# A change to a kernel

A Trainium2 kernel in raw Bass. Each change is traced through the code before it is run; then its result is given, and at the end why.

## The inputs

From the reference program:

~~~python
D_MODEL = 1024
BATCH = 1
SEQ = 256
DEPTH = 1
D_CONV = D_MODEL
CONV_WIDTH = 31
N_HEADS = 8
HEAD_DIM = 64
V_DIM = 2 * HEAD_DIM
ROT_DIM = HEAD_DIM // 4
ROPE_THETA = 500000.0
Q_BLOCK = 128
QK_W = N_HEADS * 2 * HEAD_DIM
V_W = N_HEADS * V_DIM
N_EXPERTS = 32
TOP_K = 4
D_FF = D_MODEL
SWIGLU_ALPHA = 1.702
SWIGLU_LIMIT = 7.0
EPS = 1e-6
IN_COLS = 2 * D_CONV + 2 * QK_W + V_W + 2 * D_MODEL
kernel_name = 'hybrid_conformer_diffattn_moe_block'
_drawn_inputs = setup_inputs
def setup_inputs(seed: int = 0) -> dict:
    key = jax.random.key(seed)
    ks = jax.random.split(key, 32)
    f32 = jnp.float32
    L = DEPTH
    def nrm(k, shape, scale):
        return jax.random.normal(k, shape, f32) * scale
    return {
        'x': nrm(ks[0], (BATCH, SEQ, D_MODEL), 1.0),
        'c': nrm(ks[1], (BATCH, D_MODEL), 1.0),
        'positions': (jnp.arange(SEQ, dtype=jnp.int32)[None, :]
                      + jax.random.randint(ks[2], (BATCH, 1), 0, 1024, dtype=jnp.int32)),
        'w_ada': nrm(ks[3], (L, D_MODEL, 6 * D_MODEL), 0.5 * D_MODEL ** -0.5),
        'b_ada': nrm(ks[4], (L, 6 * D_MODEL), 0.02),
        'norm1_g': 1.0 + nrm(ks[5], (L, D_MODEL), 0.1),
        'w_in': nrm(ks[6], (L, D_MODEL, IN_COLS), D_MODEL ** -0.5),
        'conv_w': nrm(ks[7], (L, CONV_WIDTH, D_CONV), CONV_WIDTH ** -0.5),
        'conv_b': nrm(ks[8], (L, D_CONV), 0.02),
        'conv_ln_g': 1.0 + nrm(ks[9], (L, D_CONV), 0.1),
        'conv_ln_b': nrm(ks[10], (L, D_CONV), 0.02),
        'w_conv_out': nrm(ks[11], (L, D_CONV, D_MODEL), D_CONV ** -0.5),
        'b_conv_out': nrm(ks[12], (L, D_MODEL), 0.02),
        'q_norm_g': 1.0 + nrm(ks[13], (L, HEAD_DIM), 0.1),
        'k_norm_g': 1.0 + nrm(ks[14], (L, HEAD_DIM), 0.1),
        'lambda_q1': nrm(ks[15], (L, HEAD_DIM), 0.1),
        'lambda_k1': nrm(ks[16], (L, HEAD_DIM), 0.1),
        'lambda_q2': nrm(ks[17], (L, HEAD_DIM), 0.1),
        'lambda_k2': nrm(ks[18], (L, HEAD_DIM), 0.1),
        'subln_g': 1.0 + nrm(ks[19], (L, V_DIM), 0.1),
        'w_attn_out': nrm(ks[20], (L, V_W, D_MODEL), V_W ** -0.5),
        'b_gate': nrm(ks[21], (L, 2 * D_MODEL), 0.02),
        'w_o': nrm(ks[22], (L, D_MODEL, D_MODEL), D_MODEL ** -0.5),
        'norm2_g': 1.0 + nrm(ks[23], (L, D_MODEL), 0.1),
        'w_router': nrm(ks[24], (L, D_MODEL, N_EXPERTS), D_MODEL ** -0.5),
        'b_router': nrm(ks[25], (L, N_EXPERTS), 0.01),
        'w_up': nrm(ks[26], (L, N_EXPERTS, D_MODEL, 2 * D_FF), D_MODEL ** -0.5),
        'b_up': nrm(ks[27], (L, N_EXPERTS, 2 * D_FF), 0.02),
        'w_down': nrm(ks[28], (L, N_EXPERTS, D_FF, D_MODEL), D_FF ** -0.5),
        'b_down': nrm(ks[29], (L, N_EXPERTS, D_MODEL), 0.02),
    }
def setup_inputs(seed=0):
    import zlib
    import numpy as np
    out = dict(_drawn_inputs(seed))
    spreads = {}
    factors = {'conv_b': 6.231,
     'conv_ln_g': 3.539,
     'conv_ln_b': 8.0,
     'b_conv_out': 6.887,
     'q_norm_g': 4.637,
     'k_norm_g': 5.349,
     'lambda_q1': 6.327,
     'lambda_k1': 8.0,
     'lambda_q2': 6.476,
     'lambda_k2': 8.0,
     'subln_g': 2.964,
     'b_gate': 8.0,
     'b_router': 4.571,
     'b_up': 8.0,
     'b_down': 8.0}
    for name, (base, spread) in spreads.items():
        noise = np.random.default_rng([zlib.crc32(name.encode()), seed]).standard_normal(out[name].shape)
        drawn = base * np.exp(spread * noise) if base else spread * noise
        out[name] = __import__('jax').numpy.asarray(drawn.astype(out[name].dtype))
    for name, factor in factors.items():
        out[name] = (out[name] * factor).astype(out[name].dtype)
    return out
~~~

## The kernel

This version passes the check below. Parts that the changes do not touch are left out, as marked.

~~~python
import math
from contextlib import ExitStack
import concourse.bass as bass
from concourse import mybir
F32 = mybir.dt.float32
BF16 = mybir.dt.bfloat16
I32 = mybir.dt.int32
U32 = mybir.dt.uint32
ALU = mybir.AluOpType
ACT = mybir.ActivationFunctionType
AX = mybir.AxisListType.X
P = 128
T = 256
TT = T // P
D = 1024
KD = D // P
NB = 512
HEADS = 8
HD = 64
VD = 128
ROT = 16
HALF = ROT // 2
THETA = 500000.0
TAPS = 31
PAD = TAPS - 1
EXPERTS = 32
TOPK = 4
SLOTS = 32
UCOLS = 64
GROUPS = P // SLOTS
# ... lines 31 to 38 left out
BLOCKF = KD * NB
RING = 6
NSLOT = 11
GATE_SLOT, VALUE_SLOT, HEAD_SLOT, CONV_SLOT, SMALL_SLOT = 6, 7, 8, 9, 10
# ... lines 43 to 51 left out
def build(nc, x, c, positions, w_ada, b_ada, norm1_g, w_in, conv_w, conv_b, conv_ln_g, conv_ln_b,
# ... lines 53 to 55 left out
    with ctx:
        def sb(name, shape, dt=F32):
            return ctx.enter_context(nc.sbuf_tensor(name, shape, dt))
        def sem(name):
            return ctx.enter_context(nc.semaphore(name))
        W = sb("weights", [P, NSLOT * BLOCKF])
        def slot(i, a=0, b=BLOCKF):
            return W[:, BLOCKF * i + a:BLOCKF * i + b]
        x_tok = sb("x_tok", [P, TT, D])
# ... lines 65 to 68 left out
        unit_ends = sb("unit_ends", [1, EXPERTS], I32)
# ... lines 70 to 72 left out
        qkT = slot(HEAD_SLOT).rearrange("p (a h t) -> p a h t", a=2, h=HEADS)
# ... lines 74 to 76 left out
        def small(shape, dt=F32):
# ... lines 78 to 80 left out
            flat = W[0:shape[0], BLOCKF * SMALL_SLOT + carved:BLOCKF * SMALL_SLOT + carved + width]
            carved += width
            assert carved <= BLOCKF
            flat = flat if dt == F32 else flat.bitcast(dt)
# ... lines 85 to 115 left out
        combT = area_q[0:EXPERTS, 512:512 + T]
# ... lines 117 to 127 left out
        place_s = area_k[:, 448:448 + P].rearrange("p (g s) -> p g s", g=GROUPS)
        sel = area_k[0:3 * EXPERTS, 576:576 + SLOTS // 2].bitcast(BF16)
# ... lines 130 to 139 left out
        ebias = late[0:3 * EXPERTS, :].bitcast(BF16)
# ... lines 141 to 161 left out
        h_bias = small([P, TT])
# ... lines 163 to 173 left out
        eps = small([P, 1])
# ... lines 175 to 190 left out
        iota_s = small([P, GROUPS, SLOTS])
# ... lines 192 to 194 left out
        PS = [ctx.enter_context(nc.psum_tensor(f"bank{i}", [P, NB], F32)) for i in range(8)]
        UP, GX, DOWN, TR = PS[0], PS[1], PS[2], PS[3]
        Y = [[PS[4], PS[5]], [PS[6], PS[7]]]
        blk_full = [sem(f"blk_full{i}") for i in range(RING)]
        w_full = [sem(f"w_full{i}") for i in range(NSLOT)]
        chunk_used = [sem(f"chunk{j}_used") for j in range(CHUNKS)]
        in_c, in_x, in_rows, in_cols, in_small, in_bias, in_moe, in_eb, in_rows2 = (
            sem(n) for n in ("in_c", "in_x", "in_rows", "in_cols", "in_small", "in_bias", "in_moe",
                             "in_eb", "in_rows2"))
# ... lines 204 to 209 stand in the diff
                             "lo_full", "lo_free"))
        xn_ready, h1T_low, h1T_high = (sem(n) for n in ("xn_ready", "h1T_low", "h1T_high"))
        bank_full = [sem(f"bank_full{i}") for i in range(4)]
        bank_free = [sem(f"bank_free{i}") for i in range(4)]
        glu_sig, qk_ready, rope_ready, rope_arg = (sem(n) for n in ("glu_sig", "qk_ready", "rope_ready", "rope_arg"))
        act_step, dve_step, x_ssq = sem("act_step"), sem("dve_step"), sem("x_ssq")
        sc_full, s_max, exp_done, pa_ready, o_ready = (
            sem(n) for n in ("sc_full", "s_max", "exp_done", "pa_ready", "o_ready"))
        on_ready, lam_arg = (
            sem(n) for n in ("on_ready", "lam_arg"))
        conv_done, csq_ready, ln_ready, sw_sig, swish_ready = (
            sem(n) for n in ("conv_done", "csq_ready", "ln_ready", "sw_sig", "swish_ready"))
        gate_ready, mixed, h_sq, h_rms, ws_ready, b2_done, pos0_ready = (
            sem(n) for n in ("gate_ready", "mixed", "h_sq", "h_rms", "ws_ready", "b2_done", "pos0_ready"))
        lg_ready, tw_ready, routed_ready, comb_ready, m_ready, oh_ready, units_ready = (
            sem(n) for n in ("lg_ready", "tw_ready", "routed_ready", "comb_ready", "m_ready",
                             "oh_ready", "units_ready"))
        mod_ready, ebias_ready, conv_sum = (sem(n) for n in ("mod_ready", "ebias_ready", "conv_sum"))
        pick_ready, pickw_ready, sel_ready, gathered, xs_ready, xt_done, xm_ready, cmb_ready = (
            sem(n) for n in ("pick_ready", "pickw_ready", "sel_ready", "gathered", "xs_ready", "xt_done", "xm_ready", "cmb_ready"))
        glu_ready, sg_ready, act_ready, t_done, actT_ready, oe_ready, combined = (
            sem(n) for n in ("glu_ready", "sg_ready", "act_ready", "t_done", "actT_ready", "oe_ready", "combined"))
        UP_DONE, DOWN_DONE = chunk_used[3], chunk_used[5]
        out_left, out_right, stored, u_step = sem("out_left"), sem("out_right"), sem("stored"), sem("u_step")
# ... lines 234 to 237 left out
        FIRST_ADA, FIRST_CONV = (0, 2, 3, 5), (1, 4)
# ... lines 239 to 263 left out
        def first_ada(i, m):
            n, col = FIRST_ADA[i], D * m + T * i
# ... lines 266 to 272 left out
        def used_by(n, use):
            used[n] = (bank_full[use % 4], use // 4 + 1)
# ... lines 275 to 278 left out
        def wslot(e, j):
            return slot(SLOT_ORDER[chunk_slot(e, j)])
        def up_chunk(e, g):
# ... lines 282 to 290 stand in the diff
            if h:
                order += [("aT", h - 1), ("o", h - 1)]
            if h == MEAN_AT:
                order += [("mean", 0)]
            if h == VAR_AT:
                order += [("var", 0)]
# ... lines 297 to 303 stand in the diff
        V_USE = [use_of["v", i] for i in range(4)]
        QKT_USE = use_of["qkT", 0]
        ADA_USE = [use_of["ada", 0], use_of["ada", 1]]
        YC_USE = [use_of["y_conv", i] for i in range(4)]
        OT_USE = use_of["oT", 0]
        YA_USE = use_of["y_attn", 0]
# ... lines 310 to 317 stand in the diff
            return use_of["gate", h]
        def aT_use(h):
            return use_of["aT", h]
        def o_use(h):
            return use_of["o", h]
# ... lines 323 to 340 left out
        def bank(use):
            return PS[use % 4]
        def conv_bank(k):
            return PS[4 + k] if k < 4 else bank(CONV_USE + k)
        def full(eng, use):
            eng.wait_ge(bank_full[use % 4], use // 4 + 1)
        def freed(eng, use):
            eng.wait_ge(bank_free[use % 4], use // 4 + 1)
        def fill(pe, use):
            if use >= 4:
                pe.wait_ge(bank_free[use % 4], use // 4)
        block = ctx.enter_context(nc.Block())
        @block.sync
        def _(sp):
            sp.dma_start(cT[:], c.rearrange("b (p k) -> p (b k)", k=KD)).then_inc(in_c, 16)
            sp.dma_start(x_tok[:], x[0].rearrange("(t p) d -> p t d", p=P)).then_inc(in_x, 16)
            for i in range(4):
                for m in range(2):
                    n, dst, src = first_ada(i, m)
                    sp.dma_start(dst, src).then_inc(blk_full[place(n)], 16)
                for h in range(2):
                    src = w_in[0, T * i:T * i + T, D * h:D * h + NB].rearrange("(k p) n -> p k n", p=P)
                    sp.dma_start(first_conv(i)[:, :, h, :], src).then_inc(conv_in[i], 16)
                if i == 0:
                    sp.wait_ge(zeroed, 1)
                    for m in range(2):
                        rows = b_ada[0, D * m:D * m + D].rearrange("(i j c) -> j i c", i=4, j=2)
                        dst = ada_bias[64 * m:64 * m + 64:32, 0, :].rearrange("j (i c) -> j i c", i=4)
                        sp.dma_start(dst, rows).then_inc(in_rows, 16)
            for n, src in enumerate(blocks):
                if n < RING:
                    continue
                sp.wait_ge(*used[n - RING])
                dst = blk(n, src.shape[1])
                for half in range(parts_of(n)):
                    pair = parts_of(n) == 2
                    sp.dma_start(dst[:, :, T * half:T * half + T] if pair else dst,
                                 src[:, :, half, :] if pair else src).then_inc(blk_full[place(n)], 16)
            def load_chunk(e, j):
                if j < 4:
# ... lines 381 to 388 stand in the diff
            full(sp, OT_USE + 3)
            load_chunk(0, 1)
            sp.wait_ge(*used[COUT0 + 1])
            load_chunk(0, 2)
            sp.wait_ge(ebias_ready, 3 * PARTS)
            load_chunk(0, 3)
            for i in range(2):
                sp.wait_ge(*used[AOUT0 + i])
                load_chunk(0, 4 + i)
            full(sp, YA_USE + 3)
            load_chunk(1, 0)
            sp.wait_ge(mixed, 4)
            load_chunk(1, 1)
# ... lines 402 to 408 stand in the diff
                for j in range(CHUNKS):
                    n = CHUNKS * e + j + NSLOT
                    if n < CHUNKS * EXPERTS:
# ... lines 412 to 421 stand in the diff
            g = nc.gpsimd
            n = 0
            def step(ins):
                nonlocal n
                n += 1
                ins.then_inc(made, 1)
                pool.wait_ge(made, n)
            step(g.memset(ones[:], 1.0))
            step(g.affine_select(out=ident[:], in_=ones[:], pattern=[[-1, P]], base=0, channel_multiplier=1,
                                 compare_op=ALU.is_equal, fill=0.0))
# ... lines 432 to 464 left out
            def parts(dst, src, rest, sem_, n):
                part(g.tensor_copy(dst[0:96, :], src[0:96, :]), sem_, n + 1)
                part(g.tensor_tensor(rest[0:96, :], src[0:96, :], dst[0:96, :], ALU.subtract), sem_, n + 2)
                for q in (1, 2):
                    rows = slice(32 * q, 32 * q + 32)
                    part(g.tensor_copy(dst[rows, :], rest[rows, :]), sem_, n + 2 + q)
                part(g.tensor_tensor(dst[64:96, :], rest[64:96, :], dst[64:96, :], ALU.subtract), sem_, n + PARTS)
# ... lines 472 to 474 left out
            for piece in range(3):
                src = b_up[0, :, D * piece:D * piece + D] if piece < 2 else b_down[0]
                dst = ebias[:, D * piece:D * piece + D]
                for q in range(3):
                    pool.dma_start(ebias_f[32 * q:32 * q + 32, :], src).then_inc(in_eb, 16)
                if piece == 0:
                    pool.wait_ge(swish_ready, KD)
                    for i in range(2):
                        for q in range(4):
                            pool.dma_start(gate1[32 * q:32 * q + 32, NB * i:NB * i + NB],
                                           modrow2[32 * i:32 * i + 32, 0, :]).then_inc(mod_ready, 16)
                        for q in range(2):
                            pool.dma_start(gate2[64 * i + 32 * q:64 * i + 32 * q + 32, :],
                                           modrow2[64 + 32 * i:96 + 32 * i, 1, :]).then_inc(mod_ready, 16)
# ... lines 489 to 494 stand in the diff
        MADE = 1 + 1 + 1 + 1 + 2 + 1 + 2 * TT + 2 + 3 + 2 + (1 + 2) + 1 + 1 + HALF + 1
        @block.scalar
        def _(act_e):
            s = nc.scalar
            def load(dst, src, into):
                act_e.dma_start(dst, src).then_inc(into, 16)
# ... lines 501 to 504 left out
            for a, b in ((0, P), (P, 2 * P - 16), (2 * P - 16, TAPS * KD)):
# ... lines 506 to 514 left out
            for tt in range(TT):
                s.activation(buf_k[:, tt, :], x_tok[:, tt, :], ACT.Square, accum_out=ssq[:, tt:tt + 1]).then_inc(x_ssq, 1)
            act_e.wait_ge(x_ssq, TT)
            act_e.wait_ge(zeroed, 1)
            s.activation(rstd[:, 0:TT], ssq[:, 0:TT], ACT.Sqrt, scale=1.0 / D, bias=eps[:]).then_inc(x_ssq, 1)
# ... lines 520 to 553 left out
            for i in range(8):
# ... lines 555 to 559 left out
                s.activation(qk_ss[:, 1, :], qk_ss[:, 0, :], ACT.Sqrt, scale=1.0 / HD, bias=eps[:]).then_inc(glu_sig, 1)
            for i in range(4):
                full(act_e, V_USE[i])
                s.copy(v_tok[:, i % 2, NB * (i // 2):NB * (i // 2) + NB], bank(V_USE[i])[:, :]).then_inc(
                    bank_free[V_USE[i] % 4], 1)
            for i in range(8):
                full(act_e, QKT_USE + i)
                dst = (qT if i < 4 else kT)[:, 2 * (i % 4):2 * (i % 4) + 2, :]
                s.copy(dst, bank(QKT_USE + i)[:, :].rearrange("p (h t) -> p h t", h=2)).then_inc(
# ... lines 569 to 579 left out
            for h in range(HEADS):
# ... lines 581 to 600 left out
                if h == VAR_AT:
                    full(act_e, VAR_USE)
                    s.activation(ln_std[:], bank(VAR_USE)[:, 0:T], ACT.Sqrt, scale=1.0 / D, bias=eps[:]).then_inc(
# ... lines 604 to 612 left out
            s.activation(rstd[:], ssq[:], ACT.Sqrt, scale=1.0 / VD, bias=eps[:]).then_inc(o_ready, 1)
# ... lines 614 to 620 left out
            def square(tt, half):
                freed(act_e, WO_USE + 2 * tt + half)
                if tt or half:
                    act_e.wait_ge(h_sq, 2 * tt + half)
                s.activation(junk, x_tok[:, tt, NB * half:NB * half + NB], ACT.Square,
                             accum_out=h_ss[:, half, tt:tt + 1]).then_inc(h_sq, 1)
            def keep_x1T(i):
                tt, half = i // 2, i % 2
                full(act_e, X1T_USE[i])
                s.copy(x1T[:, 4 * half:4 * half + 4, P * tt:P * tt + P],
                       bank(X1T_USE[i])[:, :].rearrange("p (k t) -> p k t", k=4)).then_inc(bank_free[X1T_USE[i] % 4], 1)
            for i in range(3):
# ... lines 633 to 638 stand in the diff
            for tt in range(TT):
                s.activation(rstd2[:, tt:tt + 1], h_ss[:, 1, tt:tt + 1], ACT.Sqrt, scale=1.0 / D,
                             bias=h_bias[:, tt:tt + 1]).then_inc(h_rms, 1)
            full(act_e, LGT_USE)
            s.copy(lgT_sb, bank(LGT_USE)[:, 0:T]).then_inc(bank_free[LGT_USE % 4], 1)
# ... lines 644 to 647 left out
                s.activation(ex[:, tt, :], lg[:, tt, :], ACT.Exp, bias=top_neg[:, tt:tt + 1]).then_inc(tw_ready, 1)
            act_e.wait_ge(gathered, 1)
# ... lines 650 to 656 stand in the diff
                s.activation(sg, glu, ACT.Sigmoid, scale=ALPHA).then_inc(sg_ready, 1)
                act_e.wait_ge(gathered, u + 2)
                s.copy(xg, GX[:, 0:T]).then_inc(xs_ready, 1)
                act_e.wait_ge(t_done, u + 1)
                s.copy(actT, TR[:, 0:T].rearrange("p (r s) -> p r s", r=2)).then_inc(actT_ready, 1)
                s.copy(Cmb, TR[:, T:2 * T]).then_inc(cmb_ready, 1)
# ... lines 663 to 668 stand in the diff
            n = 0
            def step(ins):
                nonlocal n
                n += 1
                ins.then_inc(dve_step, 1)
                dve.wait_ge(dve_step, n)
            step(v.memset(eps[:], EPS))
# ... lines 676 to 678 left out
            v.tensor_tensor(c_act[:], c_sig[:].unsqueeze(2).to_broadcast([P, KD, 32]),
                            cT[:].unsqueeze(2).to_broadcast([P, KD, 32]), ALU.mult).then_inc(c_ready, 1)
            dve.wait_ge(x_ssq, TT + 1)
            step(v.reciprocal(rstd[:, 0:TT], rstd[:, 0:TT]))
            for tt in range(TT):
                v.tensor_scalar(h1[:, tt, :], x_tok[:, tt, :], rstd[:, tt:tt + 1], None, ALU.mult).then_inc(xn_ready, 1)
# ... lines 685 to 716 left out
            def conv(pair, w0, w1):
                nonlocal n
                tiles = (2 * pair, 2 * pair + 1)
                if w0 == 0:
                    for k in tiles:
                        if k < 4:
                            dve.wait_ge(lo_free, k + 1)
                        else:
                            freed(dve, CONV_USE + k)
                for w in range(w0, w1):
                    for k in tiles:
                        acc = conv_acc[:, k, :]
                        if w == 0:
                            ins = v.tensor_scalar(acc, u_conv[:, k, 0:T], tap(k, 0), cols[:, k:k + 1], ALU.mult, ALU.add)
                        else:
                            dve.wait_ge(dve_step, n if w == w0 or (w == TAPS - 1 and k == tiles[1]) else n - 1)
                            ins = v.scalar_tensor_tensor(acc, u_conv[:, k, w:w + T], tap(k, w), acc,
                                                         ALU.mult, ALU.add)
                        if w < TAPS - 1:
                            n += 1
                            ins.then_inc(dve_step, 1)
                        else:
                            ins.then_inc(conv_done, 1)
# ... lines 740 to 744 left out
            dve.wait_ge(made, MADE)
# ... lines 746 to 783 left out
            for i in range(8):
                use = QK_USE + i
                tt, col, which = i % 2, NB * ((i // 2) % 2), i // 4
                dst = (q_tok, k_tok)[which][:, tt, col:col + NB].rearrange("p (g e) -> p g e", g=8)
# ... lines 788 to 795 left out
                step(v.tensor_tensor(dst, dst, qk_g[:, which, :].unsqueeze(1).to_broadcast([P, 8, HD]), ALU.mult))
                cos = rope[:, 6, tt, :].unsqueeze(1).to_broadcast([P, 8, HALF])
                sin = rope[:, 7, tt, :].unsqueeze(1).to_broadcast([P, 8, HALF])
                x1, x2 = dst[:, :, 0:HALF], dst[:, :, HALF:ROT]
# ... lines 800 to 803 left out
                v.tensor_tensor(x1, rot[:, 0, :, :], rot[:, 1, :, :], ALU.subtract)
                v.tensor_tensor(x2, rot[:, 2, :, :], rot[:, 3, :, :], ALU.add).then_inc(qk_ready, 1)
# ... lines 806 to 812 stand in the diff
            gain = cols[:, 64:72].rearrange("p (r i h) -> p i h r", r=2, i=2)
            full(dve, M2T_USE[0])
            v.tensor_copy(by_chunk[:, 0, :, :, :], columns(0, 2)).then_inc(bank_free[M2T_USE[0] % 4], 1)
# ... lines 816 to 823 stand in the diff
                    full(dve, QKT_USE + 7)
                dve.wait_ge(o_ready, 2 * h + 2)
# ... lines 826 to 832 left out
            for h in range(HEADS):
                par = h % 2
                dve.wait_ge(sc_full, h + 1)
                for blk_q, (a, b) in enumerate(((0, P), (P, 3 * P))):
                    for part in range(2):
                        at = 2 * blk_q + part
# ... lines 839 to 844 stand in the diff
                                     srec[:].rearrange("p (b c) -> p b c", c=2)[:, :, 1], lam[:, 5:6], None, ALU.mult))
                if h:
                    full(dve, aT_use(h - 1))
                for blk_q, (a, b) in enumerate(((0, P), (P, 3 * P))):
# ... lines 849 to 854 left out
                if h == MEAN_AT:
                    full(dve, MEAN_USE)
                    v.scalar_tensor_tensor(conv_acc[:], bank(MEAN_USE)[:, 0:T].unsqueeze(1).to_broadcast([P, KD, T]),
                                           -1.0 / D, conv_acc[:], ALU.mult, ALU.add).then_inc(bank_free[MEAN_USE % 4], 1)
# ... lines 859 to 898 left out
            for i in range(4):
# ... lines 900 to 904 left out
                freed(dve, use)
                v.tensor_tensor(mixT[:, 2 * i:2 * i + 2, :], m, ga, ALU.add).then_inc(mixed, 1)
            dve.wait_ge(mod_ready, 16 * 12)
            def add_branch(tt, half):
                use = WO_USE + 2 * tt + half
                cs = slice(NB * half, NB * half + NB)
                full(dve, use)
                step(v.tensor_tensor(bank(use)[:, :], bank(use)[:, :], gate1[:, cs], ALU.mult))
                v.tensor_tensor(x_tok[:, tt, cs], x_tok[:, tt, cs], bank(use)[:, :], ALU.add).then_inc(bank_free[use % 4], 1)
# ... lines 914 to 919 stand in the diff
            add_branch(1, 1)
            full(dve, X1T_USE[3])
            v.tensor_copy(x1T[:, 4:8, P:2 * P], bank(X1T_USE[3])[:, :].rearrange("p (k t) -> p k t", k=4)).then_inc(
# ... lines 923 to 929 stand in the diff
            for tt in range(TT):
                ins = v.scalar_tensor_tensor(lg[:, tt, :], bank(LG_USE)[:, EXPERTS * tt:EXPERTS * tt + EXPERTS], rstd2[:, tt:tt + 1],
                                             b2[:], ALU.mult, ALU.add)
            ins.then_inc(bank_free[LG_USE % 4], 1)
            freed(dve, LG_USE)
# ... lines 935 to 948 left out
            v.tensor_scalar(pos0[:], bank(RK_USE)[:, T + 4:T + 4 + TT], -ROUTED, None, ALU.add).then_inc(pos0_ready, 1)
            step(v.tensor_copy(ecol[0:EXPERTS, 0:1], bank(RK_USE)[0:EXPERTS, T:T + 1]))
            dve.wait_ge(pos0_ready, 1)
            for tt in range(TT):
                ins = v.tensor_scalar(pick[:, tt, :], place_s[:, 0, :], pos0[:, tt:tt + 1], rstd2[:, tt:tt + 1],
                                      ALU.is_equal, ALU.mult)
            ins.then_inc(pick_ready, 1)
            e = slice(0, EXPERTS)
# ... lines 957 to 959 left out
            v.tensor_scalar(rankT, bank(RK_USE)[0:EXPERTS, 0:T], -ROUTED, None, ALU.add).then_inc(bank_free[RK_USE % 4], 1)
            dve.wait_ge(tw_ready, 2 * TT)
            step(v.reciprocal(tsum[:], tsum[:]))
            for tt in range(TT):
# ... lines 964 to 972 stand in the diff
            v.scalar_tensor_tensor(ubase, iota_e[e, :], ecol[e, 4:5], onehot[e, :], ALU.subtract, ALU.mult).then_inc(oh_ready, 1)
            v.tensor_copy(sel, onehot[:, 0:1].to_broadcast([3 * EXPERTS, SLOTS])).then_inc(sel_ready, 1)
            def apply_mod(link, at, done):
                seen = GX[:, T:2 * T].rearrange("p (r g s) -> p r g s", r=2, g=GROUPS)
                to = xgT.rearrange("p r (g s) -> p r g s", g=GROUPS)
                link(v.tensor_tensor(to, seen, xg_scale.unsqueeze(3).to_broadcast([P, 2, GROUPS, SLOTS]), ALU.mult), at)
# ... lines 979 to 986 stand in the diff
            def make_pick(u):
                for tt in range(TT):
                    ins = v.tensor_scalar(pick[:, tt, :], place_s[:, 0, :], upos[:, tt, bass.ds(u, 1)], rstd2[:, tt:tt + 1],
                                          ALU.is_equal, ALU.mult)
                ins.then_inc(pick_ready, 1)
            def make_sel(u):
                v.tensor_copy(sel, onehot[:, bass.ds(u, 1)].to_broadcast([3 * EXPERTS, SLOTS])).then_inc(sel_ready, 1)
            count = dve.value_load(unit_ends[0:1, EXPERTS - 1:EXPERTS], min_val=EXPERTS, max_val=UCOLS - 1)
            PER_UNIT = 3
            with dve.Fori(0, count) as u:
# ... lines 997 to 1019 left out
                v.tensor_tensor(oe, DOWN[:, :], gate2, ALU.mult).then_inc(oe_ready, 1)
            for tt in range(TT):
                dve.wait_ge(combined, 2 * tt + 1)
                v.tensor_copy(x_tok[:, tt, 0:NB], Y[tt][0][:, :]).then_inc(out_left, 1)
        @block.tensor
        def _(pe):
# ... lines 1026 to 1028 left out
            def ada_rows(use, n0, i):
# ... lines 1030 to 1034 left out
                ins.then_inc(*((ada_done, 1) if i < 3 else (bank_full[use % 4], 1)))
            def mod_row(i):
                if i:
                    pe.wait_ge(mod1_ready, i)
                wait_block(FIRST_ADA[i])
                for k in range(KD):
                    for gi in range(4):
                        ins = t.matmul(PS[0][32 * gi:32 * gi + 32, 0:P], c_act[:, k, :], blk(FIRST_ADA[i])[:, k, P * gi:P * gi + P],
                                       start=(k == 0), stop=(k == KD - 1))
                ins.then_inc(row_done, 1)
            def mod_col(i):
                pe.wait_ge(row_kept, i + 1)
                t.transpose(PS[0][:, P:2 * P], modrow[:, P * i:P * i + P], ident[:]).then_inc(col_done, 1)
            def turn_x(i):
                for odd in range(2):
                    for j in range(2):
                        k = 4 * i + 2 * j + odd
                        for tt in range(TT):
                            ins = t.transpose(PS[2 + odd][:, T * j + P * tt:T * j + P * tt + P], h1[:, tt, P * k:P * k + P], ident[:])
                    ins.then_inc(xT_done, 1)
            def conv_rows(i, tiles):
                for k in tiles:
                    for half in range(2):
                        for kk in range(2):
                            ins = t.matmul(PS[4 + k][:, T * half:T * half + T], first_conv(i)[:, kk, half, P * k:P * k + P],
                                           h1T[:, 2 * i + kk, :], start=False, stop=True,
                                           skip_group_check=True)
                    if i == 3:
# ... lines 1063 to 1076 stand in the diff
            t.transpose(PS[1][:, P:P + rest], convw_rows[0:rest, 1, :], ident[0:rest, 0:rest])
            t.transpose(PS[1][:, T:T + 64], col_rows[:, :], ident[0:64, 0:64])
            for r in range(2):
# ... lines 1080 to 1085 stand in the diff
                pe.wait_ge(h1T_high, i + 1)
                pe.wait_ge(conv_in[i], 32)
                conv_rows(i, (0, 1))
                if i == 1:
                    turn_x(1)
                if i < 3:
                    mod_row(i + 1)
# ... lines 1093 to 1096 left out
            for k in range(4, KD):
# ... lines 1098 to 1106 left out
                ins.then_inc(bank_full[use % 4], 1)
            def proj(use, lhsT, tt, n):
# ... lines 1109 to 1112 left out
                ins.then_inc(bank_full[use % 4], 1)
            def channels(use, n, c, j, rhs):
# ... lines 1115 to 1118 left out
                if j == 1:
                    ins.then_inc(bank_full[use % 4], 1)
            fill(pe, ADA_USE[0])
# ... lines 1122 to 1127 left out
            fill(pe, ADA_USE[1])
            for i in range(4):
                ada_rows(ADA_USE[1], ADA0[1], i)
            def value(i):
# ... lines 1132 to 1138 stand in the diff
                freed(pe, ADA_USE[gi])
                for h in range(2):
                    for r in range(2):
# ... lines 1142 to 1149 stand in the diff
                src = (q_tok, k_tok)[i // 4]
                col = 2 * (i % 4)
                pe.wait_ge(qk_ready, 16 if i >= 4 else 8)
                for hh in range(2):
                    for tt in range(TT):
                        ins = t.transpose(bank(use)[:, T * hh + P * tt:T * hh + P * tt + P],
                                          src[:, tt, P * (col + hh):P * (col + hh) + P], ident[:])
                ins.then_inc(bank_full[use % 4], 1)
# ... lines 1158 to 1160 left out
            def turn(h):
# ... lines 1162 to 1166 left out
                ins.then_inc(bank_full[use % 4], 1)
# ... lines 1168 to 1179 left out
            for h in range(HEADS):
# ... lines 1181 to 1185 left out
                for blk_q, (a, b) in enumerate(((0, P), (P, 3 * P))):
                    for part in range(2):
                        rows = slice(HD * part, HD * part + HD)
# ... lines 1189 to 1223 left out
            for i in range(4):
# ... lines 1225 to 1229 left out
                ins.then_inc(bank_full[use % 4], 1)
# ... lines 1231 to 1241 left out
            for i in range(4):
# ... lines 1243 to 1250 left out
                ins.then_inc(bank_full[use % 4], 1)
            def turn_x1(i):
# ... lines 1253 to 1258 left out
                ins.then_inc(bank_full[use % 4], 1)
# ... lines 1260 to 1272 left out
            ins.then_inc(bank_full[LGT_USE % 4], 1)
            fill(pe, RK_USE)
            t.matmul(bank(RK_USE)[:, T + EXPERTS:T + 2 * EXPERTS], ones[:], wr_sum[:], start=True, stop=True).then_inc(b2_done, 1)
# ... lines 1276 to 1280 left out
            ins.then_inc(bank_full[LG_USE % 4], 1)
# ... lines 1282 to 1293 left out
            ins.then_inc(bank_full[RK_USE % 4], 1)
            def gather():
                for tt in range(TT):
                    for g in range(GROUPS):
                        ins = t.matmul(GX[SLOTS * g:SLOTS * g + SLOTS, 0:T], pick[:, tt, :], x_tok[:, tt, T * g:T * g + T],
                                       start=(tt == 0), stop=(tt == TT - 1))
                ins.then_inc(gathered, 1)
            def transpose_halves(bank_, at, src):
                for r in range(2):
                    ins = t.transpose(bank_[:, at + P * r:at + P * r + P], src.rearrange("p (c r) -> p r c", r=2)[:, r, :], ident[:])
                return ins
            def combine(done=None):
                for tt in range(TT):
                    for i in range(2):
                        rows = slice(P // 2 * i, P // 2 * i + P // 2)
                        ins = t.matmul(Y[tt][i][:, :], Cmb[rows, P * tt:P * tt + P], oe[rows, :], start=False, stop=True,
# ... lines 1310 to 1319 stand in the diff
            gather()
            pe.wait_ge(m_ready, 1)
            fill(pe, END_USE)
            for i in range(2):
                t.matmul(bank(END_USE)[0:3 * EXPERTS, i:i + 1], tri[:, i, :, :].rearrange("p a b -> p (a b)"), m_col[:, 0:1],
                         start=True, stop=True)
            t.matmul(bank(END_USE)[0:1, 32:32 + EXPERTS], m_col[:, 0:1], tri[:, 0, 0, :],
                     start=True, stop=True).then_inc(bank_full[END_USE % 4], 1)
# ... lines 1328 to 1330 left out
            fill(pe, CT_USE)
            for tt in range(TT):
# ... lines 1333 to 1340 stand in the diff
                t.matmul(b[:, UCOLS * tt:UCOLS * tt + UCOLS], rankT[:, P * tt:P * tt + P], onehot_b[e, :], start=False,
                         stop=(tt == TT - 1))
            freed(pe, CT_USE)
# ... lines 1344 to 1368 stand in the diff
                for tt in range(TT):
                    t.transpose(TR[:, T + P * tt:T + P * tt + P], pickw[:, tt, :], ident[:])
# ... lines 1371 to 1375 left out
                for h in range(2):
                    w = down_chunk(e, h)
                    pe.wait_ge(w_full[chunk_slot(e, 4 + h)], chunk_landed(e, 4 + h))
                    for g in range(2):
                        at = SLOTS * (2 * h + g)
                        for i in range(2):
                            for r in range(2):
                                rows = slice(SLOTS * (2 * i + r), SLOTS * (2 * i + r) + SLOTS)
# ... lines 1384 to 1413 left out
~~~

## The check

Each version is built for the chip and then run in the instruction-level simulator with its race detector on. The run must end, and the outputs must be finite and agree with the reference within bounds. A version can fail by a data race, a semaphore race, a deadlock, NaN or inf, wrong values, a read of memory that it has not written, or a refusal by the build. The simulator fills memory that was never written with NaN and refuses most reads of bytes that still belong to an earlier tile.

## Change 1, to the kernel above

~~~diff
--- before.py
+++ after.py
@@ -204,6 +204,7 @@
         made = sem("constants_made")
         zeroed = sem("bias_rows_zeroed")
         c_ready, ada_done, xT_done = (sem(n) for n in ("c_ready", "ada_done", "xT_done"))
+        place_ready, ends_ready, warm = sem("place_ready"), sem("ends_ready"), sem("sqrt_table_warm")
         conv_in = [sem(f"conv_rows{i}_in") for i in range(4)]
         row_done, row_kept, col_done, mod1_ready, vec_done, quarter_done, lo_full, lo_free = (
             sem(n) for n in ("row_done", "row_kept", "col_done", "mod1_ready", "vec_done", "quarter_done",
@@ -282,9 +283,11 @@
             return wslot(e, g).rearrange("p (r n) -> p r n", r=2)
         def down_chunk(e, h):
             return wslot(e, 4 + h).rearrange("p (g r n) -> p g r n", g=2, r=2)
+        def up_group(flat, g):
+            return flat.rearrange("p (h c b q) -> p h b c q", h=2, b=2, q=4)[:, g // 2, g % 2, :, :]
         order = [("conv", i) for i in range(4, 8)]
         order += [("ada", 0)] + [("qk", i) for i in range(8)]
-        order += [("ada", 1), ("v", 0), ("mod2T", 0), ("mod2T", 1)] + [("v", i) for i in range(1, 4)] + [("qkT", i) for i in range(8)]
+        order += [("ada", 1)] + [("v", i) for i in range(4)] + [("mod2T", 0), ("mod2T", 1)] + [("qkT", i) for i in range(8)]
         for h in range(HEADS + 1):
             if h < HEADS:
                 order += [("gate", h)]
@@ -297,7 +300,7 @@
         order += [("y_conv", i) for i in range(3)] + [("oT", i) for i in range(4)] + [("y_conv", 3)]
         order += [(name, i) for name in ("y_attn", "w_o") for i in range(4)]
         order += [("x1T", i) for i in range(4)]
-        order += [(name, 0) for name in ("lgT", "logits", "rank", "gather", "ends", "combT", "units")]
+        order += [(name, 0) for name in ("lgT", "logits", "rank", "gather", "ends", "combT")]
         use_of = {what: n for n, what in enumerate(order)}
         CONV_USE = use_of["conv", 4] - 4
         QK_USE = use_of["qk", 0]
@@ -310,8 +313,9 @@
         WO_USE = use_of["w_o", 0]
         M2T_USE = [use_of["mod2T", i] for i in range(2)]
         X1T_USE = [use_of["x1T", i] for i in range(4)]
-        LGT_USE, LG_USE, RK_USE, GA_USE, END_USE, CT_USE, UN_USE = (
-            use_of[n, 0] for n in ("lgT", "logits", "rank", "gather", "ends", "combT", "units"))
+        LGT_USE, LG_USE, RK_USE, GA_USE, END_USE, CT_USE = (
+            use_of[n, 0] for n in ("lgT", "logits", "rank", "gather", "ends", "combT"))
+        units_bank, units_full = PS[END_USE % 4], sem("units_full")
         assert GA_USE % 4 == 1
         MEAN_USE, VAR_USE = use_of["mean", 0], use_of["var", 0]
         def gate_use(h):
@@ -381,8 +385,8 @@
                     src = w_up[0, e, 2 * P * j:2 * P * j + 2 * P, :].rearrange("(p r) n -> p (r n)", r=2)
                     dst = wslot(e, j)
                 else:
-                    src = w_down[0, e, NB * (j - 4):NB * (j - 4) + NB, :].rearrange("(g p r) n -> p g (r n)", g=2, r=2)
-                    dst = wslot(e, j).rearrange("p (g n) -> p g n", g=2)
+                    src = w_down[0, e, NB * (j - 4):NB * (j - 4) + NB, :].rearrange("(p r) n -> p (r n)", r=4)
+                    dst = wslot(e, j)
                 sp.dma_start(dst, src).then_inc(w_full[chunk_slot(e, j)], 16)
             sp.wait_ge(*used[COUT0])
             load_chunk(0, 0)
@@ -402,7 +406,8 @@
             for i in range(2):
                 sp.wait_ge(*used[WO0 + i])
                 load_chunk(1, 2 + i)
-            sp.wait_ge(units_ready, 2)
+            sp.wait_ge(ends_ready, 1)
+            sp.wait_ge(units_full, 1)
             load_chunk(1, 4)
             for e in range(EXPERTS - 1):
                 end = sp.value_load(unit_ends[0:1, e:e + 1], min_val=e + 1, max_val=UCOLS - 1)
@@ -412,10 +417,8 @@
                         sp.wait_ge(chunk_used[j], end)
                         load_chunk(n // CHUNKS, n % CHUNKS)
             for tt in range(TT):
-                for i, part_ready in enumerate((out_left, out_right)):
-                    cs = slice(NB * i, NB * i + NB)
-                    sp.wait_ge(part_ready, tt + 1)
-                    sp.dma_start(out[0, tt * P:(tt + 1) * P, cs], x_tok[:, tt, cs]).then_inc(stored, 16)
+                sp.wait_ge(out_left, tt + 1)
+                sp.dma_start(out[0, tt * P:(tt + 1) * P, 0:NB], x_tok[:, tt, 0:NB]).then_inc(stored, 16)
             sp.wait_ge(stored, 16 * 2 * TT)
         @block.gpsimd
         def _(pool):
@@ -489,6 +492,8 @@
                     pool.wait_ge(mod_ready, 16 * 12)
                 pool.wait_ge(in_eb, 48 * (piece + 1))
                 parts(dst, ebias_f, ebias_r, ebias_ready, PARTS * piece)
+            pool.wait_ge(h_sq, 4)
+            g.tensor_copy(place_s, iota_s).then_inc(place_ready, 1)
             pool.wait_ge(bank_full[LGT_USE % 4], LGT_USE // 4 + 1)
             g.memset(Cmb, 0.0).then_inc(cmb_ready, 1)
             g.memset(oe, 0.0).then_inc(oe_ready, 1)
@@ -633,6 +638,7 @@
                 square(i // 2, i % 2)
             for i in range(3):
                 keep_x1T(i)
+            s.activation(h_bias[:, 0:1], eps[:], ACT.Sqrt).then_inc(warm, 1)
             square(1, 1)
             act_e.wait_ge(h_rms, 1)
             act_e.wait_ge(h_sq, 4)
@@ -650,7 +656,7 @@
             s.copy(xg, GX[:, 0:T]).then_inc(xs_ready, 1)
             full(act_e, CT_USE)
             s.copy(combT, bank(CT_USE)[0:EXPERTS, 0:T]).then_inc(bank_free[CT_USE % 4], 1)
-            act_e.wait_ge(units_ready, 2)
+            act_e.wait_ge(ends_ready, 1)
             count = act_e.value_load(unit_ends[0:1, EXPERTS - 1:EXPERTS], min_val=EXPERTS, max_val=UCOLS - 1)
             with act_e.Fori(0, count) as u:
                 act_e.wait_ge(glu_ready, u + 1)
@@ -663,6 +669,8 @@
             for tt in range(TT):
                 act_e.wait_ge(combined, 2 * tt + 2)
                 s.copy(x_tok[:, tt, NB:D], Y[tt][1][:, :]).then_inc(out_right, 1)
+                act_e.wait_ge(out_right, tt + 1)
+                act_e.dma_start(out[0, tt * P:(tt + 1) * P, NB:D], x_tok[:, tt, NB:D]).then_inc(stored, 16)
         @block.vector
         def _(dve):
             v = nc.vector
@@ -806,7 +814,8 @@
                 for stretch in between[i]:
                     conv(*stretch)
             ada_row(1)
-            conv(2, 17, 26)
+            conv(2, 17, TAPS)
+            conv(3, 0, 3)
             def columns(gi, first):
                 return bank(M2T_USE[gi])[:, :].rearrange("p (h r q z) -> p q h r z", h=2, r=2, q=4)[:, first:first + 2, :, :, 0]
             by_chunk = mod2[:, :, :].rearrange("p m (i h r) -> p m i h r", i=2, h=2)
@@ -816,8 +825,7 @@
             full(dve, M2T_USE[1])
             v.scalar_tensor_tensor(by_chunk[:, 1, :, :, :], columns(1, 0), 1.0, gain, ALU.add, ALU.mult).then_inc(
                 bank_free[M2T_USE[1] % 4], 1)
-            conv(2, 26, TAPS)
-            conv(3, 0, TAPS)
+            conv(3, 3, 11)
             def keep_o(h):
                 use = o_use(h)
                 if h == 0:
@@ -839,6 +847,8 @@
                         ins = v.tensor_reduce(smax[:, par, at:at + 1], PS[4 + 2 * par + part][:, a:b], axis=AX, op=ALU.max)
                 step(ins)
                 v.tensor_scalar(smax[:, par, :], smax[:, par, :], -(HD ** -0.5), None, ALU.mult).then_inc(s_max, 1)
+                if h < 2:
+                    conv(3, (11, 21)[h], (21, TAPS)[h])
                 dve.wait_ge(exp_done, 4 * h + 4)
                 step(v.reciprocal(srec[:], ssum[:, par, :]))
                 step(v.tensor_scalar(srec[:].rearrange("p (b c) -> p b c", c=2)[:, :, 1],
@@ -914,6 +924,7 @@
             for i in range(3):
                 add_branch(i // 2, i % 2)
             dve.wait_ge(h_sq, 3)
+            dve.wait_ge(warm, 1)
             v.tensor_scalar(h_bias[:], h_ss[:, 0, :], 1.0 / D, EPS, ALU.mult, ALU.add).then_inc(h_rms, 1)
             step(v.tensor_copy(area_k[:, 2128:2128 + KD], mod2[:, 1, :]))
             step(v.tensor_copy(area_k[:, 2128 + KD:2128 + 2 * KD], mod2[:, 0, :]))
@@ -923,7 +934,7 @@
                 bank_free[X1T_USE[3] % 4], 1)
             dve.wait_ge(h_rms, 1 + TT)
             step(v.reciprocal(rstd2, rstd2))
-            step(v.tensor_copy(place_s, iota_s))
+            dve.wait_ge(place_ready, 1)
             dve.wait_ge(b2_done, 1)
             step(v.tensor_copy(b2[:], bank(RK_USE)[:, T + EXPERTS:T + 2 * EXPERTS]))
             full(dve, LG_USE)
@@ -964,9 +975,10 @@
                 ins = v.scalar_tensor_tensor(comb[:, tt, :], ex[:, tt, :], tsum[:, tt:tt + 1], routed[:, tt, :], ALU.mult, ALU.mult)
             ins.then_inc(comb_ready, 1)
             full(dve, END_USE)
-            step(v.tensor_copy(unit_ends[:], bank(END_USE)[0:1, 32:32 + EXPERTS]))
+            v.tensor_copy(unit_ends[:], bank(END_USE)[0:1, 32:32 + EXPERTS]).then_inc(ends_ready, 1)
             v.tensor_copy(ecol[:, 3:5], bank(END_USE)[0:3 * EXPERTS, 0:2]).then_inc(bank_free[END_USE % 4], 1)
             freed(dve, END_USE)
+            dve.wait_ge(ends_ready, 1)
             step(v.tensor_scalar(u_end, iota_e[0:3 * EXPERTS, :], ecol[:, 3:4], None, ALU.is_ge))
             step(v.scalar_tensor_tensor(onehot, iota_e[0:3 * EXPERTS, :], ecol[:, 4:5], u_end, ALU.is_ge, ALU.subtract))
             v.tensor_copy(onehot_b, onehot).then_inc(oh_ready, 1)
@@ -979,8 +991,8 @@
                 v.tensor_tensor(to, to, xg_shift.unsqueeze(3).to_broadcast([P, 2, GROUPS, SLOTS]), ALU.add).then_inc(done, 1)
             dve.wait_ge(xt_done, 1)
             apply_mod(lambda ins, at: step(ins), 0, xm_ready)
-            full(dve, UN_USE)
-            b = bank(UN_USE)
+            dve.wait_ge(units_full, 1)
+            b = units_bank
             v.tensor_copy(upos, b[:, 0:TT * UCOLS].rearrange("p (t u) -> p t u", t=TT)).then_inc(units_ready, 1)
             v.tensor_copy(uwt, b[:, 128:128 + TT * UCOLS].rearrange("p (t u) -> p t u", t=TT)).then_inc(units_ready, 1)
             dve.wait_ge(units_ready, 2)
@@ -1063,14 +1075,10 @@
                         ins.then_inc(lo_full, 1)
                     elif k == 3:
                         ins.then_inc(quarter_done, 1)
-            pe.wait_ge(c_ready, 1)
-            mod_row(0)
-            pe.wait_ge(made, MADE)
+            pe.wait_ge(made, 4)
             for k in range(4):
                 t.matmul(PS[4 + k].rearrange("p (a c) -> p a c", a=4), identb[:],
                          maskb[:, P:2 * P].unsqueeze(1).to_broadcast([P, 4, P]), start=True, stop=True, skip_group_check=True)
-            pe.wait_ge(xn_ready, TT)
-            turn_x(0)
             pe.wait_ge(in_cols, 16 * 11)
             rest = TAPS * KD - P
             t.transpose(PS[1][:, 0:P], convw_rows[:, 0, :], ident[:])
@@ -1080,6 +1088,11 @@
                 ins = t.transpose(PS[1][:, T + 64 + 4 * r:T + 68 + 4 * r], norm2_rows.rearrange("p (c r) -> p r c", r=2)[:, r, :],
                                   ident[0:4, 0:4])
             ins.then_inc(vec_done, 1)
+            pe.wait_ge(c_ready, 1)
+            mod_row(0)
+            pe.wait_ge(made, MADE)
+            pe.wait_ge(xn_ready, TT)
+            turn_x(0)
             mod_col(0)
             for i in range(4):
                 pe.wait_ge(h1T_low, i + 1)
@@ -1132,7 +1145,8 @@
                 if i % 2 == 0:
                     wait_block(V0 + i // 2)
                 proj(V_USE[i], h1T, i % 2, V0 + i // 2)
-            value(0)
+            for i in range(4):
+                value(i)
             for gi in range(2):
                 use = M2T_USE[gi]
                 fill(pe, use)
@@ -1142,8 +1156,6 @@
                         ins = t.transpose(bank(use)[:, P * (2 * h + r):P * (2 * h + r) + P],
                                           modrow2[:, gi, T * h:T * h + T].rearrange("p (c r) -> p r c", r=2)[:, r, :], ident[:])
                 ins.then_inc(bank_full[use % 4], 1)
-            for i in range(1, 4):
-                value(i)
             for i in range(8):
                 use = QKT_USE + i
                 fill(pe, use)
@@ -1310,10 +1322,13 @@
                                        skip_group_check=True)
                         if done is not None:
                             ins.then_inc(done, 1)
-            def bias_rows(bank_, groups, col):
-                for n_, g in enumerate(groups):
-                    t.matmul(bank_[SLOTS * g:SLOTS * g + SLOTS, :], sel, ebias[:, col + NB * n_:col + NB * n_ + NB],
-                             start=True, stop=False)
+            def bias_rows(bank_, groups, rows):
+                for g in groups:
+                    t.matmul(bank_[SLOTS * g:SLOTS * g + SLOTS, :], sel, rows(g), start=True, stop=False)
+            def up_bias(g):
+                return up_group(ebias[:, 0:2 * D], g)
+            def down_bias(g):
+                return ebias[:, 2 * D + NB * (g // 2):2 * D + NB * (g // 2) + NB]
             e = slice(0, EXPERTS)
             fill(pe, GA_USE)
             pe.wait_ge(pick_ready, 1)
@@ -1333,8 +1348,8 @@
                 ins = t.transpose(bank(CT_USE)[0:EXPERTS, P * tt:P * tt + P], comb[:, tt, :], ident[:])
             ins.then_inc(bank_full[CT_USE % 4], 1)
             pe.wait_ge(oh_ready, 2)
-            fill(pe, UN_USE)
-            b = bank(UN_USE)
+            freed(pe, END_USE)
+            b = units_bank
             t.matmul(b[:, 0:TT * UCOLS].rearrange("p (t u) -> p t u", t=TT), down_b[:],
                      ubase.unsqueeze(1).to_broadcast([EXPERTS, TT, UCOLS]), start=True, stop=False)
             for tt in range(TT):
@@ -1344,25 +1359,26 @@
             for tt in range(TT):
                 ins = t.matmul(b[:, P + UCOLS * tt:P + UCOLS * tt + UCOLS], combT[:, P * tt:P * tt + P], onehot[e, :],
                                start=True, stop=True)
-            ins.then_inc(bank_full[UN_USE % 4], 1)
+            ins.then_inc(units_full, 1)
             pe.wait_ge(ebias_ready, 3 * PARTS)
-            pe.wait_ge(units_ready, 2)
+            pe.wait_ge(ends_ready, 1)
             def unit(e, u):
                 pe.wait_ge(xm_ready, u + 1)
                 pe.wait_ge(sel_ready, u + 1)
-                bias_rows(UP, range(GROUPS), 0)
+                bias_rows(UP, range(GROUPS), up_bias)
                 for j in range(4):
                     w = up_chunk(e, j)
                     pe.wait_ge(w_full[chunk_slot(e, j)], chunk_landed(e, j))
                     for r in range(2):
                         for g in range(GROUPS):
                             ins = t.matmul(UP[SLOTS * g:SLOTS * g + SLOTS, :], xgT[:, r, SLOTS * j:SLOTS * j + SLOTS],
-                                           w[:, r, NB * g:NB * g + NB], start=False, stop=(j == 3 and r == 1))
+                                           up_group(w[:, r, :], g), start=False, stop=(j == 3 and r == 1))
                     ins.then_inc(chunk_used[j], 1)
                 pe.wait_ge(oe_ready, u + 1)
                 pe.wait_ge(cmb_ready, u + 1)
                 combine()
-                bias_rows(DOWN, (0, 2), 2 * D)
+                pe.wait_ge(units_ready, 2)
+                bias_rows(DOWN, (0, 2), down_bias)
                 pe.wait_ge(pick_ready, u + 2)
                 gather()
                 pe.wait_ge(pickw_ready, u + 1)
~~~

### Trace

1. Hunks in order.
- New semaphores `place_ready`, `ends_ready`, `warm`.
- `up_group` is a column view. `order` moves `mod2T` behind all `v` and drops `units`.
- `units_bank = PS[END_USE % 4]`, with semaphore `units_full`.
- The down-chunk DMA takes four rows per partition.
- SP waits `ends_ready` and `units_full` before chunk (1,4). SP stores left halves; ACT stores right halves.
- Pool writes `place_s`. ACT adds a Sqrt into `h_bias`, guarded by `warm`.
- `conv(3, ...)` is spread over heads 0 and 1.
- DVE signals `ends_ready` and reads `units_bank`.
- The PE prologue is reordered behind `made` 4; all `value(i)` run first; the bias rows use views; `units_ready` moves to before the DOWN bias.

2. Does the new up layout agree with the new down layout? In `up_group`, 2048 = 2·c·2·4, so c = 128 and each group has 128·4 = 512 columns. Group g = 2h+b, bank column n = 4c+q holds source column 1024h+8c+4b+q. The lines that split glu from linear are left out. `actT` is [P, 2, 128], made from a 256-column activation on all 128 partitions, which fits an interleaved glu/linear split. Before the change, group G then held features 256G+m, and the down rows 512h+256g+2p+r agreed with G = 2h+g, m = 2p+r. A split into halves would leave glu on 64 partitions, which does not fit that printed shape.

3. With interleaving, even q in the new layout gives feature 512h+4c+2b+q/2 at m = 2c+q/2. Setting m = 2p+r gives c = p and feature 512h+4p+2b+r. The new DMA `"(p r) n -> p (r n)", r=4` seen through `"p (g r n)"` gives row 512h+4p+2g+r, with g = b. Sample: group 3, m = 255 gives 512+508+2+1 = 1023; down h=1, g=1, p=127, r=1 gives 1023. Group 1, m = 0 gives feature 2 on both sides. The DMA shape is [128, 4096] = BLOCKF. The bias uses the same `up_group` on `ebias[:, 0:2 * D]`, and `down_bias(0)`, `down_bias(2)` give columns 2D and 2D+512 as before.

4. Is the moving operand legal? It is [K, 128, 4] with steps 8 and 1, partitions from dim 0, 512 outputs in one bank. The destination stays `[32, 512]`, two-dimensional. Whether the builder demands equal rank is not printed, and the Trainium skill does not say; element counts agree. A small risk of refusal remains.

5. The bank sequence. Old: ada1 13, v0 14, mod2T 15 and 16, v1 to v3 17 to 19. New: v 14 to 17, mod2T 18 and 19, qkT from 20. v3 (17, bank 1) needs ada1 freed, which DVE does in `ada_row(1)` after qk. mod2T 18 (bank 2) needs v0 copied by ACT, and 19 (bank 3) needs v1; ACT copies v in order without needing mod2T. qkT(2) needs use 18, freed by DVE after `conv(3, 0, 3)`. No cycle appears.

6. Convolution counters. `conv(3,0,3)`: at w=1, tile 6 waits n-1, which is its own w=0 increment. `conv(3,3,11)`, `(11,21)` and `(21,31)` each wait full n at their first w. At w=30 tile 6 waits n-1 (its w=29) and tile 7, through the special case, waits n. All taps 0 to 30 are covered once. `conv(2,17,TAPS)` likewise finishes tiles 4 and 5. Heads 0 and 1 run the pieces before `exp_done` is awaited, and the pieces wait only on `dve_step`, so DVE cannot stall there. Could ACT wait for `conv_done` too early, or could something in heads 0 and 1 overwrite `u_conv`? The ACT head lines, `MEAN_AT` and the `u_conv` address are left out; this stays open.

7. `h_bias`: ACT writes it, `warm` rises, and DVE waits `warm` before overwriting. ACT reaches that line after `keep_x1T(2)`, whose transpose needs bank w_o(2), freed by `add_branch(1, 0)`, already issued on DVE before the wait. The body of `turn_x1` is left out; its natural inputs are ready by then. `square(1,1)` and `h_rms` follow without a loop of waits. The Sqrt's input `eps` was written long before.

8. `place_s` on Pool: `iota_s` is Pool's own constant, completed under `made`. DVE waits `place_ready` before `pick`. The write lands after `h_sq` 4 instead of after `h_rms` 3. Other tenants of `area_k[:, 448:576]` at that time are not printed. SBUF to SBUF is legal on Pool.

9. END and units. `GA_USE % 4 == 1` puts rank in bank 0, gather 1, ends 2, combT 3. The units now go to bank 2 (DOWN), not bank 0. PE waits `oh_ready` 2 and `freed(pe, END_USE)`. Both END reads precede these: `unit_ends` is closed by `dve.wait_ge(ends_ready, 1)` before `oh_ready`, and `ecol` by `bank_free`.

10. The removed `fill(pe, UN_USE)` also waited for rank's bank, so it guarded PE's read of `rankT` and the write of UP in bank 0. What orders them now? The `rankT` copy is issued on DVE before the instructions that raise `oh_ready`. The skill's PSUM page calls the VectorE queue strict FIFO, and the passing kernel relies on such completion order visibly: `x1`'s subtract has no increment and PE takes only `qk_ready` from the following add. `pe.wait_ge(oh_ready, 2)` closes both uses.

11. UP in unit 0 may now start before the units copies; it is bank 0 while DVE reads bank 2. DOWN's first write follows `pe.wait_ge(units_ready, 2)` inside `unit`, which DVE reaches after `xt_done` and `units_full`. `xm_ready` is raised before those copies, so PE advances up to that wait and DVE does not depend on it in turn. In later trips the threshold is already met.

12. Chunk (1,4) may now land before `apply_mod` and the copies. `units_full` proves the units matmuls have read their operands. The DVE inputs `xg_scale`, `xg_shift`, `place_s`, `rstd2` and `onehot` are used in the loop as well, so they must outlive the loaded slot. All `value_load`s shown follow `ends_ready`.

13. PE prologue: mask matmuls wait `made` 4. The sum for `MADE` begins 1+1+1+1 and the first two steps are `ones` and `ident`; whether `identb` and `maskb[:, P:2 * P]` are third and fourth lies in left-out lines. The transposes into PS[1] need `ident` (step 2) and `in_cols`. `mod_row(0)` and `turn_x(0)` keep `c_ready`, MADE and `xn_ready`.

14. Stores: two from SP and two from ACT make 64 = 16·2·TT. ACT waits `out_right` tt+1 before its DMA reads the bytes, and only the full total is awaited.

15. Weighing: no printed line yields a certain fault. The open places are `made` 4, tenants of moved memory, the conv placement and the operand rank. The riskiest new access is the UP/`rankT` use without the old bank wait, closed by `pe.wait_ge(oh_ready, 2)`. The forecast is a pass, with a race as the main alternative.

Verdict before the run: it passes the check (chance of passing: 77 in 100).

### Result

The version passed the check. It also gave the right result on a Trainium2 chip.

## Why change 1 passed

A near version failed with a data race:

~~~text
PsumBankConflict: PSUM bank conflict (core 0): PE WRITE(bank0) and the earlier DVE READ(bank0) both use PSUM bank 0, partitions 0-31, and nothing orders them: the earlier instruction is DVE instruction #576 and engine PE is only synchronized with DVE instructions through #574.
Prior Instruction I-2366 : DVE TensorCopy out=[dt.float32@u_conv_set+1488:[[2288, 128], [1, 128]]] in=[dt.float32@bank0_set+128:[[512, 128], [1, 128]]]  update:S[units_ready]++1
[cut]
~~~

From that version to this one (the hunks that bear on the fault; one other is left out):

~~~diff
--- before.py
+++ after.py
@@ -301,5 +301,5 @@
         order += [(name, i) for name in ("y_attn", "w_o") for i in range(4)]
         order += [("x1T", i) for i in range(4)]
-        order += [(name, 0) for name in ("lgT", "logits", "rank", "gather", "ends", "combT", "units")]
+        order += [(name, 0) for name in ("lgT", "logits", "rank", "gather", "ends", "combT")]
         use_of = {what: n for n, what in enumerate(order)}
         CONV_USE = use_of["conv", 4] - 4
@@ -314,6 +314,7 @@
         M2T_USE = [use_of["mod2T", i] for i in range(2)]
         X1T_USE = [use_of["x1T", i] for i in range(4)]
-        LGT_USE, LG_USE, RK_USE, GA_USE, END_USE, CT_USE, UN_USE = (
-            use_of[n, 0] for n in ("lgT", "logits", "rank", "gather", "ends", "combT", "units"))
+        LGT_USE, LG_USE, RK_USE, GA_USE, END_USE, CT_USE = (
+            use_of[n, 0] for n in ("lgT", "logits", "rank", "gather", "ends", "combT"))
+        units_bank, units_full = PS[END_USE % 4], sem("units_full")
         assert GA_USE % 4 == 1
         MEAN_USE, VAR_USE = use_of["mean", 0], use_of["var", 0]
@@ -991,6 +992,6 @@
             dve.wait_ge(xt_done, 1)
             apply_mod(lambda ins, at: step(ins), 0, xm_ready)
-            full(dve, UN_USE)
-            b = bank(UN_USE)
+            dve.wait_ge(units_full, 1)
+            b = units_bank
             v.tensor_copy(upos, b[:, 0:TT * UCOLS].rearrange("p (t u) -> p t u", t=TT)).then_inc(units_ready, 1)
             v.tensor_copy(uwt, b[:, 128:128 + TT * UCOLS].rearrange("p (t u) -> p t u", t=TT)).then_inc(units_ready, 1)
@@ -1348,6 +1349,6 @@
             ins.then_inc(bank_full[CT_USE % 4], 1)
             pe.wait_ge(oh_ready, 2)
-            fill(pe, UN_USE)
-            b = bank(UN_USE)
+            freed(pe, END_USE)
+            b = units_bank
             t.matmul(b[:, 0:TT * UCOLS].rearrange("p (t u) -> p t u", t=TT), down_b[:],
                      ubase.unsqueeze(1).to_broadcast([EXPERTS, TT, UCOLS]), start=True, stop=False)
@@ -1359,5 +1360,5 @@
                 ins = t.matmul(b[:, P + UCOLS * tt:P + UCOLS * tt + UCOLS], combT[:, P * tt:P * tt + P], onehot[e, :],
                                start=True, stop=True)
-            ins.then_inc(bank_full[UN_USE % 4], 1)
+            ins.then_inc(units_full, 1)
             pe.wait_ge(ebias_ready, 3 * PARTS)
             pe.wait_ge(ends_ready, 1)
@@ -1377,4 +1378,5 @@
                 pe.wait_ge(cmb_ready, u + 1)
                 combine()
+                pe.wait_ge(units_ready, 2)
                 bias_rows(DOWN, (0, 2), down_bias)
                 pe.wait_ge(pick_ready, u + 2)
~~~

The riskiest point is where the units products sit when unit 0 starts. The change replaces PE's early wait on `units_ready` by `pe.wait_ge(ends_ready, 1)`. PE may then enter `unit` on `xm_ready` and `sel_ready` and write `UP`, which is `PS[0]`, before DVE has copied the units.

In the near version `units` follows `combT` in `order`. With `assert GA_USE % 4 == 1`, the uses from `rank` to `units` fall in banks 0, 1, 2, 3, 0. The message shows the `uwt` copy (`bank0_set+128`, `units_ready`) as DVE #576, with PE synchronized only through #574. That is likely the `xm_ready` add, two instructions earlier. The PE write is not named; it is likely `bias_rows(UP, ...)`.

Here `units_bank = PS[END_USE % 4]` is bank 2, so the early UP writes miss it. Bank 2 is also `DOWN`, and `pe.wait_ge(units_ready, 2)` stands before `bias_rows(DOWN, (0, 2), down_bias)`. `freed(pe, END_USE)` guards the earlier reads of that bank.

The rule is in the message and on the PSUM page: two engines must not use one bank and quadrant unordered, because the hardware does not arbitrate.

The trace in hindsight. The forecast was right. Step 11 decided it: "it is bank 0 while DVE reads bank 2", with `units_ready` 2 ahead of DOWN; step 9 supplies the banks. 

Step 15 ranks `rankT` and the lost bank wait as riskiest. The near version's failure was the neighbouring hazard, the units copies against UP.

Step 10 rests on VectorE queue order. Steps 2, 6, 8, 12 and 13 rested partly on left-out lines or a guess: the glu split, `u_conv`, tenants of `area_k`, the reused slot and `made` 4. The pass settles these doubts for the checker, along with the operand rank in step 4. The chip run gave right values but does not prove every ordering.

To carry over. When a wait on a PSUM reader is moved later so the next stage can start early, list every bank that stage writes before the moved wait, and check that the pending reads lie in none of them.
